# A change to a kernel

A Trainium2 kernel in raw Bass. Each change is traced through the code before it is run; then its result is given, and at the end why.

## The inputs

From the reference program:

~~~python
D_MODEL = 1024
BATCH = 1
SEQ = 256
DEPTH = 2
D_FF = 2816
NORM_EPS = 1e-6
FFN_RES_WEIGHT = 0.5
GM_WIDTH = 512
GM_GROUPS = 4
GM_CHUNK = 128
RET_HEADS = 4
RET_DK = 64
RET_DV = 128
RET_CHUNK = 128
NSA_HEADS = 8
NSA_KV = 2
NSA_REP = NSA_HEADS // NSA_KV
NSA_DH = 64
CMP_LEN = 32
CMP_STRIDE = 16
CMP_HIDDEN = 128
SLC_BLOCK = 64
N_SELECT = 16
WINDOW = 512
Q_BLOCK = 128
N_NSA_BRANCH = 3
N_MIXERS = 3
MIX_WIDTH = 512
IN_SPLITS = (GM_WIDTH, GM_WIDTH, RET_HEADS * RET_DK, RET_HEADS * RET_DK, RET_HEADS * RET_DV, RET_HEADS * RET_DV, NSA_HEADS * NSA_DH, 6 * NSA_KV * NSA_DH, N_NSA_BRANCH * NSA_HEADS)
D_IN = sum(IN_SPLITS)
BIG = 1e9
NEG = -1e30
_first_inputs = first_inputs
_narrow_inputs = first_inputs
GRID_W = 64
HEAD_DIM = 64
BRANCH_WIDTH = 512
N_BRANCHES = 4
FOURIER_GROUPS = 8
FOURIER_GROUP_DIM = BRANCH_WIDTH // FOURIER_GROUPS
GQA_Q_HEADS = 8
GQA_KV_HEADS = 2
MLSTM_HEADS = 4
MLSTM_HEAD_DIM = BRANCH_WIDTH // MLSTM_HEADS
MLSTM_CHUNK = 128
CONV_W = 3
def setup_inputs(seed=0):
    out = dict(first_inputs(seed))
    for name, value in second_inputs(seed + 1).items():
        if name != "x":
            out[name + "_2"] = value
    return out
def setup_inputs(seed=0):
    import zlib
    import numpy as np
    out = dict(_drawn_inputs(seed))
    spreads = {}
    factors = {'norm_mix_g_2': 5.202,
     'qk_norm_g_2': 8.0,
     'mlstm_norm_g_2': 8.0,
     'diff_lambda_2': 3.142,
     'diff_norm_g_2': 8.0,
     'norm_ffn_g_2': 6.305,
     'conv_b_2': 8.0,
     'final_norm_g_2': 2.735}
    for name, (base, spread) in spreads.items():
        noise = np.random.default_rng([zlib.crc32(name.encode()), seed]).standard_normal(out[name].shape)
        drawn = base * np.exp(spread * noise) if base else spread * noise
        out[name] = __import__('jax').numpy.asarray(drawn.astype(out[name].dtype))
    for name, factor in factors.items():
        out[name] = (out[name] * factor).astype(out[name].dtype)
    return out
~~~

## The kernel

This version passes the check below. Parts that the changes do not touch are left out, as marked.

~~~python
import math
from contextlib import ExitStack
import numpy as np
import concourse.bass as bass
from concourse import mybir
F32 = mybir.dt.float32
F32R = mybir.dt.float32r
ALU = mybir.AluOpType
ACT = mybir.ActivationFunctionType
AX = mybir.AxisListType
P = 128
D = 1024
KC = D // P
SEQ = 256
NT = SEQ // P
DEPTH = 2
D_FF = 2816
FFN_PAIRS = D_FF // 256
# ... lines 19 to 22 left out
SLOTS = 5
BW = 512
YC = BW // P
FFN_TILES = 3 * FFN_PAIRS
# ... lines 27 to 48 left out
FCH = D_FF // P
COLS2 = 2 * KC + 4 * FCH + 1
C2_MIX, C2_FFN, C2_CONV, C2_GB = 0, KC, 2 * KC, 2 * KC + 4 * FCH
# ... lines 52 to 54 left out
DIFF_HEADS = 4
class Overlay:
    def __init__(self, nc, ctx, size, name="overlay"):
        self.nc = nc
        self.base = nc.sbuf_base + (-nc.sbuf_base) % 32
        self.size = size
        ctx.enter_context(nc.sbuf_tensor(name, [P, size // 4], F32))
    def at(self, name, offset, shape, dt):
        assert offset % 32 == 0 and offset + 4 * math.prod(shape[1:]) <= self.size, name
        return self.nc.alloc_sbuf_tensor_at(name, shape, dt, offset=self.base + offset)
class Phase:
    def __init__(self, nc, overlay, prefix):
        self.nc, self.overlay, self.prefix, self.ctx = nc, overlay, prefix, ExitStack()
        self.sems, self.bufs, self.end = {}, {}, 0
    def sb(self, name, shape, dt=F32):
        if name not in self.bufs:
            self.bufs[name] = self.overlay.at(self.prefix + name, self.end, shape, dt)
            self.end += -(-4 * math.prod(shape[1:]) // 32) * 32
        return self.bufs[name]
    def sem(self, name):
        if name not in self.sems:
            self.sems[name] = self.ctx.enter_context(self.nc.semaphore(self.prefix + name))
        return self.sems[name]
# ... lines 78 to 83 left out
class Region:
    def __init__(self, ph, size):
        self.ph, self.size = ph, size
        self.base = ph.end
        ph.sb("region", [P, size // 4])
    def at(self, name, offset, shape, dt=F32):
        assert offset + 4 * math.prod(shape[1:]) <= self.size, name
        if name not in self.ph.bufs:
            self.ph.bufs[name] = self.ph.overlay.at(self.ph.prefix + name, self.base + offset, shape, dt)
        return self.ph.bufs[name]
class Core:
    def __init__(self, nc, ctx):
        def sb(name, shape, dt=F32):
# ... lines 97 to 104 stand in the diff
        self.hi = [sb(f"w_hi{i}", [P, TILE], F32R) for i in range(SLOTS)]
        self.ident = sb("ident", [P, P])
        self.neg_half = sb("neg_half", [P, 32])
        self.mean_sq, self.rstd = sb("x_mean_sq", [P, 2, NT, 2]), sb("x_rstd", [P, 2, NT])
        self.bank = [ctx.enter_context(nc.psum_tensor(f"bank{i}", [P, 512], F32)) for i in range(8)]
        sem = lambda name: ctx.enter_context(nc.semaphore(name))
        self.landed = [sem(f"w_landed{i}") for i in range(SLOTS)]
        self.hi_done = [sem(f"w_hi_done{i}") for i in range(SLOTS)]
        self.lo_done = [sem(f"w_lo_done{i}") for i in range(SLOTS)]
        self.used = [sem(f"w_used{i}") for i in range(SLOTS)]
        self.res_ok, self.squared, self.rooted, self.xn_dve, self.xn_act, self.turned, self.hT_hi_ok, self.hT_lo_ok = (
            sem(n) for n in ("x_res_ok", "x_squared", "x_rooted", "xn_dve", "xn_act", "x_turned", "hT_hi_ok",
                             "hT_lo_ok"))
        self.sums, self.roots, self.norms, self.convs = 0, 0, 0, 0
    def rsqrt(self, pool, out, mean_square, sem, before):
        pool.tensor_scalar(out, mean_square, EPS, None, ALU.add).then_inc(sem, 1)
        pool.wait_ge(sem, before + 1)
        n = mean_square.shape[-1]
        pool.tensor_tensor(out, out, self.neg_half[:, 0:n], ALU.pow).then_inc(sem, 1)
class Ring:
    def __init__(self, k, tiles):
        self.k, self.tiles, self.places, self.signals = k, tiles, [], []
        self.loaded = self.hi = self.lo = 0
# ... lines 128 to 132 left out
        self.slot = [n % SLOTS for n in range(len(self.places))]
        self.nth, self.before = [], []
# ... lines 135 to 140 left out
    def loads_to(self, sp, n):
        for m in range(self.loaded, min(n, len(self.places))):
            slot, at = self.slot[m], self.places[m]
            if self.before[m]:
                sp.wait_ge(self.k.used[slot], self.before[m])
            sp.dma_start(self.k.raw[slot][:], self.tiles[at:at + 1].rearrange("a p n -> (a p) n")
                         ).then_inc(self.k.landed[slot], 16)
            self.loaded = m + 1
    def hi_to(self, act, n):
        k = self.k
        for m in range(self.hi, min(n, len(self.places))):
            slot = self.slot[m]
            act.wait_ge(k.landed[slot], 16 * self.nth[m])
            act.activation(k.hi[slot][:], k.raw[slot][:], ACT.Copy).then_inc(k.hi_done[slot], 1)
            self.hi = m + 1
    def lo_to(self, dve, n):
        k = self.k
        for m in range(self.lo, min(n, len(self.places))):
            slot = self.slot[m]
            dve.wait_ge(k.hi_done[slot], self.nth[m])
            dve.tensor_tensor(k.lo[slot][:], k.raw[slot][:], k.hi[slot][:].bitcast(F32), ALU.subtract
                              ).then_inc(k.lo_done[slot], 1)
            self.lo = m + 1
    def ready(self, pe, n):
        pe.wait_ge(self.k.lo_done[self.slot[n]], self.nth[n])
    def wait_used(self, eng, n, signal):
        eng.wait_ge(self.k.used[self.slot[n]], self.before[n] + signal)
class Link:
    def __init__(self, eng, sem):
        self.eng, self.sem, self.n = eng, sem, 0
    def __call__(self, ins):
        self.n += 1
        ins.then_inc(self.sem, 1)
        self.eng.wait_ge(self.sem, self.n)
# ... lines 175 to 179 left out
class Sum:
    def __init__(self, k, beside=None):
        self.k, self.halves = k, halves_of(k.sums, beside)
        k.sums += 2
    def made(self, t, n):
        return self.k.res_ok, 2 * self.halves[t] + n + 1
class Root:
    def __init__(self, k, sq, made, beside=None):
        self.k, self.sq, self.made, self.halves = k, sq, made, halves_of(k.roots, beside)
        q = k.roots // 2 % 2
        k.roots += 2
        self.ms, self.out = k.mean_sq[:, q], k.rstd[:, q]
# ... lines 192 to 211 left out
class RowScale:
    def __init__(self, k, root, grow, grow_in, beside):
        self.k, self.root, self.grow, self.grow_in = k, root, grow, grow_in
        self.sum = Sum(k, beside)
# ... lines 216 to 223 left out
class Norm:
    def __init__(self, k, root, gain, banks, xn):
        self.k, self.root, self.gain, self.xn, self.q = k, root, gain, xn, k.norms
        self.banks = [k.bank[b] for b in banks]
        k.norms += 1
# ... lines 229 to 271 left out
class Join:
    def __init__(self, k, end, add, roots, scale, norm):
        self.k, self.end, self.add, self.roots, self.scale, self.norm = k, end, add, roots, scale, norm
# ... lines 275 to 298 left out
ALL = slice(0, SEQ)
def features_major(pe, k, slot, half, out, ts=ALL, ready=None):
    for c in range(KC):
        if ready is not None:
            ready(c)
        at = c * 256 + half * P
        last = three_passes(pe, out, (k.hi[slot][:, at:at + P], k.lo[slot][:, at:at + P]),
                            (k.hT_hi[:, c, ts], k.hT_lo[:, c, ts]), c == 0, c == KC - 1)
    return last
def tokens_major(pe, k, slot, t, out, ready=None):
    for c in range(KC):
        if ready is not None:
            ready(c)
        w = slice(c * 256, c * 256 + out.shape[-1])
# ... lines 313 to 328 stand in the diff
        self.cv = [r.at(f"ffn_conv{j}", at + 2048 + 1024 * j, [P, SEQ]) for j in range(2)]
# ... lines 330 to 335 stand in the diff
        self.first = [r.at(f"ffn_first{j}", at + 8192 + 4096 * j, [P, NT, 256]) for j in range(2)]
        self.which, self.first_ok, self.first_mm = which, *([ph.sem(f"ffn_{n}{j}") for j in range(2)]
# ... lines 338 to 344 stand in the diff
        return self.n0 + (3 * i - 1 + j if i else j)
    def down_at(self, i):
        return self.n0 + (3 * i + 4 if i < FFN_PAIRS - 1 else 3 * i + 2)
    def up(self, pe, i, j):
# ... lines 349 to 366 stand in the diff
    def turn(self, pe, j):
        pe.wait_ge(self.first_ok[j], self.which + 1)
        for half in range(2):
            for t in range(NT):
                last = pe.transpose(self.ab0[j][:, half * SEQ + t * P:half * SEQ + (t + 1) * P],
                                    self.first[j][:, t, half * P:(half + 1) * P], self.k.ident[:])
        last.then_inc(self.first_mm[j], 1)
    def down(self, pe, i, t, j):
        k, slot = self.k, self.k.ring.slot[self.down_at(i)]
# ... lines 376 to 382 left out
    def tensor(self, pe, following):
        k, N = self.k, FFN_PAIRS
        used = lambda i: k.used[k.ring.slot[self.down_at(i)]]
# ... lines 386 to 390 left out
        for i in range(1, N):
# ... lines 392 to 396 left out
            if i < N - 1:
                k.ring.ready(pe, self.down_at(i - 1))
                for j in range(2):
                    pe.wait_ge(self.glo_done[j], self.base + i)
                    for t in range(NT):
                        last = self.down(pe, i - 1, t, j)
                last.then_inc(used(i - 1), 1)
        for t in range(NT):
            for i in (N - 2, N - 1):
                k.ring.ready(pe, self.down_at(i))
                for j in range(2):
                    pe.wait_ge(self.glo_done[j], self.base + i + 1)
                    if following is not None and t == 1 and i == N - 1 and j == 1:
                        following.tensor(pe, 0)
                    last = self.down(pe, i, t, j)
                if t or i == N - 1:
                    last.then_inc(used(i), 1)
    def scalar(self, act):
# ... lines 415 to 421 stand in the diff
            self.activate(act, 0, j)
        for j in range(2):
# ... lines 424 to 455 stand in the diff
            self.k.ring.wait_used(act, self.down_at(i - 2), 1)
        act.activation(self.g_hi[i % 2][j][:], self.g[j][:], ACT.Copy).then_inc(self.ghi_done[j], 1)
    def vector(self, dve):
        ring = self.k.ring
        ring.lo_to(dve, self.n0 + SLOTS - 1)
        for j in range(2):
            self.combine(dve, 0, j)
        ring.lo_to(dve, self.n0 + SLOTS)
# ... lines 464 to 478 stand in the diff
            dve.scalar_tensor_tensor(out=cv[:, 1:SEQ], in0=a[:, 0:SEQ - 1], scalar=tap[:, 0:1], in1=cv[:, 1:SEQ],
                                     op0=ALU.mult, op1=ALU.add).then_inc(self.conv1[j], 1)
            dve.wait_ge(self.conv1[j], self.conv_base + i + 1)
# ... lines 482 to 490 stand in the diff
                          ).then_inc(self.glo_done[j], 1)
    def add(self, dve, t):
        k = self.k
        k.ring.wait_used(dve, self.down_at(FFN_PAIRS - 1), 1 + t)
        for n in range(2):
            xs = k.x[:, t, n * 512:(n + 1) * 512]
            dve.scalar_tensor_tensor(out=xs, in0=self.acc[t][n][:], scalar=self.res, in1=xs, op0=ALU.mult, op1=ALU.add
                                     ).then_inc(k.res_ok, 1)
class Turn:
    def __init__(self, k, ph, name, y, split, before=None, scale=1.0):
        self.k, self.y, self.before, self.scale = k, y, before, scale
        self.hi, self.lo = split
        self.turned, self.hi_ok, self.lo_ok = (ph.sem(name + n) for n in ("_turned", "_hi_done", "_lo_done"))
# ... lines 504 to 509 left out
    def scalar(self, act):
        if self.before is not None:
            self.k.ring.wait_used(act, *self.before)
        for c in range(YC):
            act.wait_ge(self.turned, c + 1)
            act.activation(self.hi[:, c], self.k.bank[c][:, 0:SEQ], ACT.Copy, scale=self.scale).then_inc(self.hi_ok, 1)
# ... lines 516 to 527 left out
class Fill:
    def __init__(self, k, ph, n0, norm, roles, branches, half_bias, gate, mix, ys):
        self.norm = norm
# ... lines 531 to 551 left out
        self.act_out, self.dve_out, self.gated, self.taken, self.mixed = (ph.sem(n) for n in (
# ... lines 553 to 557 left out
        for u, (n, h, last, group, role) in enumerate(self.units):
# ... lines 559 to 574 left out
        self.n0 = self.units[0][0]
        self.marks = {}
        self.at = {"pe": 0, "act": 0, "dve": 0}
# ... lines 578 to 597 left out
    def product(self, pe, u):
        k = self.k
        n, half, last_half, group, role = self.units[u]
        slot, bank = k.ring.slot[n], self.bank(group)
# ... lines 602 to 605 left out
        if role[0] == "gate":
            features_major(pe, k, slot, half, bank[:, 0:SEQ]).then_inc(k.used[slot], 1)
        elif role[0] == "branch":
# ... lines 609 to 617 left out
            last.then_inc(k.used[slot], 1)
        else:
# ... lines 620 to 623 left out
            if last_half:
                last.then_inc(k.used[slot], 1)
    def out_view(self, group, role):
        bank = self.bank(group)
# ... lines 628 to 634 left out
    def activate(self, act, u):
        k = self.k
        n, half, last_half, group, role = self.units[u]
        if role[0] == "gate":
            b, c = role[1:]
            k.ring.wait_used(act, n, half + 1)
            if b and c % 4 == 0:
                act.wait_ge(self.mixed, self.mix_at[self.half_end[b - 1, c // 4] - 1])
            bias = self.half_bias[:, b * KC + c:b * KC + c + 1] if self.half_bias is not None else 0.0
            act.activation(self.gate[:, c], self.bank(group)[:, 0:SEQ], ACT.Tanh, bias=bias,
                           scale=0.5).then_inc(self.gated, 1)
        elif role[0] != "branch" and last_half and role[3] == "act":
            k.ring.wait_used(act, n, 1)
            func, scale = role[1]
            act.activation(role[2], self.out_view(group, role), func, scale=scale).then_inc(self.act_out, 1)
        if last_half:
            k.ring.hi_to(act, n + SLOTS)
    def combine(self, dve, u):
        k = self.k
        n, half, last_half, group, role = self.units[u]
        if role[0] == "branch":
            b, c = role[1:]
            k.ring.wait_used(dve, n, half + 1)
# ... lines 658 to 674 left out
class Out:
    def __init__(self, k, ph, f, mix_hi, mix_lo, free):
        self.k, self.f, self.mix_hi, self.mix_lo, self.free = k, f, mix_hi, mix_lo, free
        self.mhi_ok, self.mlo_ok = (ph.sem(n) for n in ("mhi_ok", "mlo_ok"))
        self.end = f.out0 + OUT_TILES
        self.sum = Sum(k)
        b = max(b for b, _ in f.half_end)
        self.ends = [f.half_end[b, half] for half in range(2)]
    def product(self, pe, m, j, t):
        k, slot = self.k, self.k.ring.slot[self.f.out0 + m]
# ... lines 685 to 691 left out
    def tensor(self, pe, following):
        k, f = self.k, self.f
        used = lambda m: k.used[k.ring.slot[f.out0 + m]]
# ... lines 695 to 697 left out
        for m in range(2):
# ... lines 699 to 702 left out
            last.then_inc(used(m), 1)
        pe.wait_ge(self.mlo_ok, 2)
        for t in range(NT):
            for m in range(2, OUT_TILES):
# ... lines 707 to 711 left out
                if t or m == OUT_TILES - 1:
                    last.then_inc(used(m), 1)
    def scalar(self, act):
        k, f = self.k, self.f
        for half in range(2):
            f.scalar_to(act, self.ends[half])
            act.wait_ge(f.mixed, f.mix_at[self.ends[half] - 1])
            hs = slice(4 * half, 4 * half + 4)
            act.activation(self.mix_hi[:, hs], f.mix[:, hs], ACT.Copy, scale=0.5).then_inc(self.mhi_ok, 1)
        k.ring.hi_to(act, self.end + 2)
    def vector(self, dve):
        k, f = self.k, self.f
        for half in range(2):
            f.vector_to(dve, self.ends[half])
            dve.wait_ge(self.mhi_ok, half + 1)
# ... lines 727 to 737 left out
class Gmlp:
    G = 4
    def __init__(self, k, ph, f, r, uT, v, split):
        self.k, self.f, self.uT, self.v = k, f, uT, v
        self.y_hi, self.y_lo = split
        self.rows = r.at("gm_rows", 8192, [P, 3 * BW])
        self.wT = r.at("gm_wT", 14336, [P, self.G, P])
        self.yT = r.at("gm_yT", 16384, [P, self.G, SEQ])
        self.st, self.mv = r.at("gm_st", 20480, [P, NT, 6]), r.at("gm_mv", 20544, [P, NT, 2])
        self.rs = r.at("gm_rs", 20576, [P, NT])
        (self.w_in, self.rows_in, self.masked, self.chain, self.rooted, self.mixed, self.v_ok, self.y_ok, self.hi_ok,
         self.lo_ok) = (ph.sem("gm_" + n) for n in ("w_in", "rows_in", "masked", "chain", "rooted", "mixed", "v_ok",
                                                    "y_ok", "hi_ok", "lo_ok"))
# ... lines 751 to 804 left out
    def scalar(self, act):
        self.f.scalar(act, "gm_mix")
        act.wait_ge(self.y_ok, NT)
        act.activation(self.y_hi[:], self.yT[:], ACT.Copy).then_inc(self.hi_ok, 1)
RET_HEADS = 4
SPAN = 3 * P
class Retention:
    def __init__(self, k, ph, f, r, qT, kT, v, gate, decay, split, after):
        self.k, self.f, self.qT, self.kT, self.v, self.gate, self.decay = k, f, qT, kT, v, gate, decay
        self.after = after
        self.rows = r.at("ret_rows", 20608, [P, 2 * BW])
        self.p = [r.at(f"ret_p{j}", 24704 + 1536 * j, [P, SPAN]) for j in range(2)]
        self.st, self.mv = r.at("ret_st", 27776, [P, NT * RET_HEADS, 6]), r.at("ret_mv", 27968, [P, NT * RET_HEADS, 2])
        self.rs = r.at("ret_rs", 28032, [P, NT * RET_HEADS])
        self.y = r.at("ret_y", 28096, [P, NT, BW])
        (self.rows_in, self.s_ok, self.p_ok, self.pv_ok, self.chain, self.var_ok, self.rooted, self.y_ok) = (
            ph.sem("ret_" + n) for n in ("rows_in", "s_ok", "p_ok", "pv_ok", "chain", "var_ok", "rooted", "y_ok"))
        self.turn = Turn(k, ph, "ret", self.y, split)
# ... lines 823 to 903 left out
class Compressed:
    N = 32
    def __init__(self, k, ph, f, r, qT, kcvcT, gates, cbias, y, gmlp, ret):
        N = self.N
        self.k, self.f, self.qT, self.kcvcT, self.gates, self.cbias, self.y = k, f, qT, kcvcT, gates, cbias, y
        self.y_made = (ph.sem("cmp_chain"), 8)
# ... lines 910 to 919 left out
        (self.swap_in, self.small_in, self.w1_in, self.zeroed, self.win_ok, self.hid_mm, self.hid_ok, self.rep_ok,
         self.kc_mm, self.kc_ok, self.sc_mm, self.sc_ok, self.pr_ok, self.pt_mm, self.pt_ok, self.pv_mm, self.chain) = (
            ph.sem("cmp_" + n) for n in (
# ... lines 923 to 1068 left out
class Attention:
    U = 2 * NSA_H
    def __init__(self, k, ph, f, r, qT, kskwT, vsvw, gates, dist, y, split, before, cmp):
        self.k, self.f, self.qT, self.kskwT, self.vsvw, self.gates, self.dist, self.y = (
            k, f, qT, kskwT, vsvw, gates, dist, y)
        self.cmp = cmp
        self.sc, self.pr, self.pT = ([r.at(f"nsa_{n}{j}", at + 1536 * j, [P, SPAN]) for j in range(2)]
                                     for n, at in (("sc", 28928), ("pr", 32000), ("pT", 35072)))
        self.nm, self.sm = r.at("nsa_nm", 38144, [P, self.U, NT]), r.at("nsa_sm", 38272, [P, 2, NT, NSA_H])
        self.tmp = r.at("nsa_tmp", 38400, [P, NT, BW])
        (self.qk_mm, self.sc_ok, self.nm_ok, self.pr_ok, self.pt_mm, self.pt_ok, self.pv_mm, self.chain, self.y_ok,
         self.read_ok) = (ph.sem("nsa_" + n) for n in ("qk_mm", "sc_ok", "nm_ok", "pr_ok", "pt_mm", "pt_ok", "pv_mm",
                                                       "chain", "y_ok", "read_ok"))
        self.turn = Turn(k, ph, "nsa", y, split, before, 0.5)
        self.spans = ((0, P, 0), (P, SPAN, 1))
# ... lines 1084 to 1170 left out
    def scalar(self, act):
# ... lines 1172 to 1180 left out
        def copy(u):
            act.wait_ge(self.pt_mm, u + 1)
            if u >= 2:
                act.wait_ge(self.pv_mm, u - 1)
            act.activation(pT[u % 2][:], self.k.bank[2 + u % 2][:, 0:SPAN], ACT.Copy).then_inc(self.pt_ok, 1)
# ... lines 1186 to 1194 left out
class Fourier:
    def __init__(self, k, ph, f, r, aT, dft_feat, dft_seq, split):
        self.k, self.f, self.aT, self.dft_feat, self.dft_seq = k, f, aT, dft_feat, dft_seq
        self.y_hi, self.y_lo = split
        self.out_bank = [k.bank[b] for b in (4, 5, 0, 1)]
        self.m = r.at("four_m", 26624, [P, NT, YC, 256])
        self.m_mm, self.m_ok, self.y_mm, self.hi_ok, self.lo_ok = (ph.sem("four_" + n) for n in (
            "m_mm", "m_ok", "y_mm", "hi_ok", "lo_ok"))
# ... lines 1203 to 1241 left out
class Gqa:
    NH = 10
    def __init__(self, k, ph, f, r, qkv, rows, cc, ss, split, fourier):
        NH = self.NH
        self.k, self.f, self.qkv, self.rows, self.cc, self.ss, self.fourier = k, f, qkv, rows, cc, ss, fourier
        self.sq, self.qn = r.at("gqa_sq", 11264, [P, NT, 640]), r.at("gqa_qn", 16384, [P, NT, 640])
        self.qT = r.at("gqa_qT", 21504, [P, 5, SEQ])
        self.pr = [r.at(f"gqa_pr{j}", 26624 + 2048 * j, [P, NT, SEQ]) for j in range(2)]
        self.pT = [r.at(f"gqa_pT{j}", 30720 + 2048 * j, [P, 2 * SEQ]) for j in range(2)]
        self.ms, self.rs = r.at("gqa_ms", 34816, [P, NT * NH]), r.at("gqa_rs", 34912, [P, NT * NH])
        self.mx, self.nm = r.at("gqa_mx", 35008, [P, GQA_H, NT]), r.at("gqa_nm", 35072, [P, GQA_H, NT])
        self.sm = r.at("gqa_sm", 35136, [P, NT, GQA_H])
        self.y = r.at("gqa_y", 11264, [P, NT, BW])
        (self.sq_ok, self.ms_ok, self.rooted, self.rope_ok, self.qt_mm, self.qt_ok, self.qk_mm, self.nm_ok, self.pr_ok,
         self.pt_mm, self.pt_ok, self.pv_mm, self.y_ok, self.chain) = (ph.sem("gqa_" + n) for n in (
             "sq_ok", "ms_ok", "rooted", "rope_ok", "qt_mm", "qt_ok", "qk_mm", "nm_ok", "pr_ok", "pt_mm", "pt_ok",
             "pv_mm", "y_ok", "chain"))
        self.turn = Turn(k, ph, "gqa", self.y, split)
    def squares(self, act):
        self.f.scalar(act, "gqa_in")
        act.wait_ge(*self.f.proj_out[self.f.n0 + 2])
        act.activation(self.sq[:], self.qkv[:, :, 0:640], ACT.Square, scale=64 ** -0.5).then_inc(self.sq_ok, 1)
    def scalar(self, act):
        k, f = self.k, self.f
        f.scalar(act, "gqa_qT")
        for c in range(5):
            act.wait_ge(self.qt_mm, c + 1)
            act.activation(self.qT[:, c], k.bank[c][:, 0:SEQ], ACT.Copy).then_inc(self.qt_ok, 1)
        for u in range(GQA_H):
# ... lines 1271 to 1274 left out
            for t in range(NT):
                last = act.activation(self.pr[u % 2][:, t], k.bank[u % 2][:, t * SEQ:(t + 1) * SEQ], ACT.Exp,
                                      bias=self.nm[:, u, t:t + 1], scale=64 ** -0.5,
# ... lines 1278 to 1398 left out
class Mlstm:
    def __init__(self, k, ph, f, r, qT, kT, va, ones, og, gt, gbias, far, rows, split, before, after):
        self.k, self.f, self.qT, self.kT, self.va, self.og, self.gt, self.gbias = k, f, qT, kT, va, og, gt, gbias
        self.ones, self.far, self.rows, self.after = ones, far, rows, after
# ... lines 1403 to 1414 left out
        (self.zeroed, self.nab_ok, self.exp_ok, self.ln_ok, self.rows_ok, self.col_mm, self.col_ok, self.m_mm, self.w_ok,
         self.s_mm, self.p_ok, self.pv_mm, self.h_ok, self.sq_ok, self.ms_ok, self.rooted, self.y_ok, self.chain) = (
            ph.sem("ml_" + n) for n in (
# ... lines 1418 to 1512 left out
    def scalar(self, act):
# ... lines 1514 to 1517 left out
        act.activation(nab[:], nab[:], ACT.Ln, bias=1.0).then_inc(self.ln_ok, 1)
        f.scalar(act, "ml_cols")
        act.wait_ge(self.col_mm, 1)
        cols = k.bank[0][:, 0:32].rearrange("p (x d t h) -> p x d t h", x=2, d=2, t=NT)
        act.activation(self.acol[:], cols[:, 0], ACT.Copy)
        act.activation(self.ecol[:], cols[:, 1], ACT.Exp, scale=-1.0).then_inc(self.col_ok, 1)
        act.wait_ge(self.col_ok, 1)
        for h in range(ML_H):
# ... lines 1526 to 1529 left out
            for d, kc, lo, hi in self.spans:
                last = act.activation(w[h % 2][:, d, lo:hi], k.bank[d][:, lo:hi], ACT.Exp, scale=-1.0,
                                      bias=self.acol[:, d, kc, h:h + 1])
# ... lines 1533 to 1535 left out
        act.activation(self.sq, self.y[:], ACT.Square, scale=P ** -0.5).then_inc(self.sq_ok, 1)
# ... lines 1537 to 1602 left out
class Differential:
    U = 2 * DIFF_HEADS
    def __init__(self, k, ph, f, r, qT, kT, v, dbias, rows, lam0, split, before, after):
        U = self.U
        self.k, self.f, self.qT, self.kT, self.v, self.dbias, self.rows, self.lam0 = k, f, qT, kT, v, dbias, rows, lam0
        self.after = after
# ... lines 1609 to 1617 left out
        (self.dots_ok, self.lexp_ok, self.qk_mm, self.sc_ok, self.nm_ok, self.pr_ok, self.wt_ok, self.wt_mm, self.wT_ok,
         self.pv_mm, self.h_ok, self.sq_ok, self.ms_ok, self.rooted, self.y_ok, self.chain) = (ph.sem("df_" + n) for n in (
# ... lines 1620 to 1625 left out
    def vector(self, dve):
# ... lines 1627 to 1675 left out
        dve.wait_ge(self.pv_mm, DIFF_HEADS)
# ... lines 1677 to 1696 left out
    def scalar(self, act):
# ... lines 1698 to 1708 left out
        def copy(h):
            act.wait_ge(self.wt_mm, h + 1)
            if h >= 2:
                act.wait_ge(self.pv_mm, h - 1)
            act.activation(wT[h % 2][:], k.bank[2 + h % 2][:], ACT.Copy).then_inc(self.wT_ok, 1)
# ... lines 1714 to 1723 left out
        act.activation(self.sq[:], self.y[:], ACT.Square, scale=P ** -0.5).then_inc(self.sq_ok, 1)
        f.scalar(act, "df_y")
        self.turn.scalar(act)
    def tensor(self, pe):
# ... lines 1728 to 1758 left out
        for h in range(DIFF_HEADS + 2):
# ... lines 1760 to 1764 left out
            if 1 <= h <= DIFF_HEADS:
                turn_w(h - 1)
            if h >= 2:
                pv(h - 2)
        f.tensor(pe, 2)
        f.mark("df_ms")
        f.tensor(pe, 3)
        f.mark("df_y")
        pe.wait_ge(self.y_ok, 1)
        self.turn.tensor(pe)
class Start:
    W = 2 * SEQ
# ... lines 1777 to 1783 stand in the diff
        k, w = self.k, self.w
        x = w["x"].rearrange("(t p) d -> p t d", p=P)
        sp.dma_start(k.x[:, 0], x[:, 0]).then_inc(self.x_in[0], 16)
        sp.dma_start(k.ident[:], w["ident"]).then_inc(self.small_in, 16)
        sp.dma_start(self.cols1[:], w["cols1"].rearrange("l p n -> p l n")).then_inc(self.small_in, 16)
        sp.dma_start(self.rel[:], w["rel"]).then_inc(self.rel_in, 16)
        sp.dma_start(self.onehot[:], w["onehot"]).then_inc(self.rel_in, 16)
        k.ring.loads_to(sp, 1)
        sp.dma_start(k.x[:, 1], x[:, 1]).then_inc(self.x_in[1], 16)
        k.ring.loads_to(sp, 5)
        sp.wait_ge(self.copied, DIFF_HEADS)
        sp.dma_start(line_dram.rearrange("h p n -> p h n"), self.line[:]).then_inc(self.line_out, 16)
# ... lines 1796 to 1799 left out
        for h in range(DIFF_HEADS):
            line = bass.AP(line_dram.tensor, h * P * self.W + SEQ - P, [[self.W - 1, P], [1, SPAN]])
            sp.dma_start(shifted[:, h], line).then_inc(bias_in, 16)
# ... lines 1803 to 1809 left out
    def vector(self, dve):
        k, norm = self.k, self.norm
        for h in range(DIFF_HEADS):
            dve.wait_ge(self.made, h + 1)
            dve.tensor_copy(self.line[:, h], k.bank[4 + h][:]).then_inc(self.copied, 1)
# ... lines 1815 to 1820 left out
        k, norm = self.k, self.norm
# ... lines 1822 to 1837 left out
class Middle1:
    def __init__(self, k, ph, r, l, n0, norm, half_bias, tables):
        self.k, self.l, self.n0, self.norm, self.ph = k, l, n0, norm, ph
# ... lines 1841 to 1866 left out
        self.end, self.sum, self.add = self.out.end, self.out.sum, self.out.add
# ... lines 1868 to 1876 left out
        k, l, n0 = self.k, self.l, self.n0
# ... lines 1878 to 1903 left out
class Middle2:
    def __init__(self, k, ph, r, l, n0, norm, cols, rows, lam0, dbias, tables, ones):
        self.k, self.l, self.n0, self.norm, self.ph = k, l, n0, norm, ph
# ... lines 1907 to 1934 left out
        self.end, self.sum, self.add = self.out.end, self.out.sum, self.out.add
# ... lines 1936 to 1981 left out
def program(nc, w, out):
    with ExitStack() as ctx:
        k = Core(nc, ctx)
        sb = lambda name, shape: ctx.enter_context(nc.sbuf_tensor(name, shape, F32))
        sem = lambda name: ctx.enter_context(nc.semaphore(name))
        cols1, half_bias = sb("cols1", [P, DEPTH, COLS1]), sb("half_bias", [P, DEPTH, BRANCHES1 * KC])
        cols2, shifted = sb("cols2", [P, DEPTH, COLS2]), sb("shifted", [P, DIFF_HEADS, SPAN])
        x_in = [sem(f"x_in{t}") for t in range(NT)]
        kept1_in, kept2_in, rows2_in, bias_in, grow_in, ones_ok, stored = (sem(n) for n in (
            "kept1_in", "kept2_in", "rows2_in", "bias_in", "grow_in", "ones_ok", "stored"))
        line_dram = nc.dram_tensor("rel_line", [DIFF_HEADS, P, 2 * SEQ], F32).ap()
        overlay = Overlay(nc, ctx, OVERLAY)
        ring = k.ring = Ring(k, w["tiles"])
        at1, at2 = [], []
        for l in range(DEPTH):
            base = l * STREAM1
# ... lines 1998 to 2000 left out
        for l in range(DEPTH):
            base = BLOCK2_AT + l * STREAM2
# ... lines 2003 to 2005 left out
        ffn = Phase(nc, overlay, "f_")
        p1 = Phase(nc, overlay, "a_")
        decay, dist, cbias = p1.sb("decay", [P, RET_HEADS, SPAN]), p1.sb("dist", [P, SPAN]), p1.sb("cbias", [P, NT * NSA_H, 32])
        p1.end = 15456
        r1 = Region(p1, 47424)
        xn1, sq1 = r1.at("xn", 0, [P, NT, D]), r1.at("sq", 16384, [P, 2, 512])
        xn1m, sq1m = r1.at("xn_m", 16384, [P, NT, D]), r1.at("sq_m", 39040, [P, 2, 512])
        grow1 = r1.at("grow", 8192, [P, D])
        root = Root(k, sq1, lambda t, n: (x_in[t], 16))
        norm = Norm(k, root, cols1[:, 0, C1_FFN1:C1_FFN1 + KC], (2, 3, 6, 7), xn1)
        start = Start(k, r1, w, sem, cols1, half_bias, root, norm, x_in)
        first, mid, second, joins = [], [], [], []
# ... lines 2018 to 2024 stand in the diff
            mid.append(Middle1(k, p1, r1, l, m, norm, half_bias[:, l], (decay, dist, cbias)))
# ... lines 2026 to 2032 stand in the diff
            else:
                scale = RowScale(k, roots[0], grow1, (grow_in, 16), second[l].sum)
                roots.append(Root(k, sq1, scale.sum.made, roots[0]))
                gain = cols2[:, 0, C2_MIX:C2_MIX + KC]
            norm = Norm(k, roots[-1], gain, (2, 3, 6, 7) if l + 1 < DEPTH else (0, 1, 2, 3), xn1)
            joins.append(Join(k, second[l].end, second[l].add, roots, scale, norm))
        p1.ctx.close()
        p2 = Phase(nc, overlay, "b_")
        dft_feat, dft_seq = p2.sb("dft_feat", [P, 256]), p2.sb("dft_seq", [P, NT, 2 * SEQ])
        cc, ss, far = p2.sb("rope_cos", [P, NT, 64]), p2.sb("rope_sin", [P, NT, 64]), p2.sb("far", [P, 2, P])
        va, rows2, lam0 = p2.sb("va", [P, NT, ML_H, VA]), p2.sb("rows2", [P, ROWS2]), p2.sb("lam0", [P, DEPTH, 2])
        r2 = Region(p2, 37024)
        xn2, sq2 = r2.at("xn", 26624, [P, NT, D]), r2.at("sq", 21504, [P, 2, 512])
        xn2m, sq2m = r2.at("xn_m", 0, [P, NT, D]), r2.at("sq_m", 8192, [P, 2, 512])
        grow2 = r2.at("grow", 26624, [P, D])
        mixer, last = [], []
        for l in range(DEPTH):
            cols = cols2[:, l]
            m, b = at2[l]
            mixer.append(Middle2(k, p2, r2, l, m, norm, cols, rows2, lam0[:, l], windows(shifted),
                                 (dft_feat, dft_seq, cc, ss, far, va), (ones_ok, 1)))
# ... lines 2054 to 2060 stand in the diff
            else:
                scale = RowScale(k, root, grow2, (grow_in, 32), last[l].sum)
            joins.append(Join(k, last[l].end, last[l].add, [root], scale, norm))
        p2.ctx.close()
        stages = [s for l in range(DEPTH) for s in (first[l], mid[l], second[l])]
        stages += [s for l in range(DEPTH) for s in (mixer[l], last[l])]
        kept1 = [(decay[:], w["decay"].rearrange("p (h s) -> p h s", h=RET_HEADS)), (dist[:], w["dist"]),
                 (cbias[:], w["cbias"].rearrange("p (a n) -> p a n", n=32)),
                 (cols2[:], w["cols2"].rearrange("l p n -> p l n"))]
        kept2 = [(dft_feat[:], w["dft_feat"]), (dft_seq[:], w["dft_seq"].rearrange("p (t n) -> p t n", t=NT)),
# ... lines 2071 to 2073 left out
        with nc.Block() as block:
# ... lines 2075 to 2080 left out
            def _(sp):
# ... lines 2082 to 2102 left out
                for t in range(NT):
                    for n in range(2):
                        sp.wait_ge(*joins[-1].scale.sum.made(t, n))
# ... lines 2106 to 2121 left out
            def _(pool):
                start.pool(pool)
                for l in range(DEPTH):
# ... lines 2125 to 2127 left out
                    pool.wait_ge(second[l].g_done[0], second[l].base + 1)
# ... lines 2129 to 2132 left out
                for l in range(DEPTH):
                    mixer[l].pool(pool)
                    joins[3 * DEPTH + 2 * l].pool(pool)
                    pool.wait_ge(last[l].g_done[0], last[l].base + 1)
# ... lines 2137 to 2161 left out
        at = np.cumsum([0, 512, 512, 256, 256, 512, 512, 512, 768, 24])
# ... lines 2163 to 2198 left out
def layout2(i):
    streams = []
    for l in range(DEPTH):
        w = i["w_in_2"][l]
        at = np.cumsum([0, 512, 512, 128, 128, 512, 512, 512, 512, 16, 512, 512, 512, 4096])
        a, bq, bk, bv, cq, ck, cv, co, cg, dq, dk, dv, gates = (w[:, s:e] for s, e in zip(at[:-1], at[1:]))
# ... lines 2205 to 2227 left out
    norm = (SEQ * 64) ** -0.5
# ... lines 2229 to 2266 left out
~~~

## The check

Each version is built for the chip and then run in the instruction-level simulator with its race detector on. The run must end, and the outputs must be finite and agree with the reference within bounds. A version can fail by a data race, a semaphore race, a deadlock, NaN or inf, wrong values, a read of memory that it has not written, or a refusal by the build. The simulator fills memory that was never written with NaN and refuses most reads of bytes that still belong to an earlier tile.

## Change 1, to the kernel above

~~~diff
--- before.py
+++ after.py
@@ -97,8 +97,8 @@
             return ctx.enter_context(nc.sbuf_tensor(name, shape, dt))
         self.nc = nc
         self.x = sb("x_res", [P, NT, D])
-        self.hT_hi = sb("hT_hi", [P, KC, SEQ], F32R)
-        self.hT_lo = sb("hT_lo", [P, KC, SEQ], F32R)
+        self.hT = sb("hT", [P, KC, 2, SEQ], F32R)
+        self.hT_hi, self.hT_lo = self.hT[:, :, 0], self.hT[:, :, 1]
         slots = Overlay(nc, ctx, 4 * SLOTS * TILE, "w_slots")
         self.raw = [slots.at(f"w_raw{i}", 4 * TILE * i, [P, TILE], F32) for i in range(SLOTS)]
         self.lo = [slots.at(f"w_lo{i}", 4 * TILE * i, [P, TILE], F32R) for i in range(SLOTS)]
@@ -313,16 +313,21 @@
         last = three_passes(pe, out, (k.hT_hi[:, c, t * P:(t + 1) * P], k.hT_lo[:, c, t * P:(t + 1) * P]),
                             (k.hi[slot][:, w], k.lo[slot][:, w]), c == 0, c == KC - 1)
     return last
+def with_both(pe, k, slot, half, bank):
+    for c in range(KC):
+        at = c * 256 + half * P
+        pe.matmul(bank[:], k.hi[slot][:, at:at + P], k.hT[:, c].rearrange("p a s -> p (a s)"), start=c == 0, stop=False)
+        last = pe.matmul(bank[:, SEQ:2 * SEQ], k.lo[slot][:, at:at + P], k.hT_hi[:, c], start=False, stop=c == KC - 1)
+    return last
 def ffn_places(base):
     N = FFN_PAIRS
     out = [base, base + 1]
     for i in range(1, N):
         out += [base + 2 * i, base + 2 * i + 1, base + 2 * N + i - 1]
     return out + [base + 3 * N - 1]
-FFN_SIGNALS = [1] * (FFN_TILES - 1) + [2]
-FFN_BYTES = 14336
+FFN_SIGNALS = [1, 1] + [2, 2, 1] * (FFN_PAIRS - 1) + [2]
 class Ffn:
-    def __init__(self, k, ph, r, at, n0, which, norm, conv, res):
+    def __init__(self, k, ph, r, at, b_at, n0, which, norm, conv, res):
         self.k, self.n0, self.norm, self.conv, self.res, self.base = k, n0, norm, conv, res, which * FFN_PAIRS
         self.end = n0 + FFN_TILES
         self.s1 = [r.at(f"ffn_act{j}", at + 1024 * j, [P, SEQ]) for j in range(2)]
@@ -330,6 +335,9 @@
         self.g = [r.at(f"ffn_g{j}", at + 4096 + 1024 * j, [P, SEQ]) for j in range(2)]
         self.g_hi, self.g_lo = ([[r.at(f"ffn_g_{n}{i}{j}", at + a + 2048 * i + 1024 * j, [P, SEQ], F32R)
                                   for j in range(2)] for i in range(2)] for n, a in (("hi", 6144), ("lo", 10240)))
+        self.b = [r.at(f"ffn_b{j}", b_at + 1024 * j, [P, SEQ]) for j in range(2)]
+        self.copied, self.summed = ([ph.sem(f"ffn_{n}{j}") for j in range(2)] for n in ("copied", "summed"))
+        self.parts_base = 2 * which * (FFN_PAIRS - 1)
         self.act_done, self.g_done, self.ghi_done, self.glo_done, self.mid_done, self.conv1, self.conv2 = (
             [ph.sem(f"ffn_{n}{j}") for j in range(2)] for n in (
                 "act_done", "g_done", "ghi_done", "glo_done", "mid_done", "conv1", "conv2"))
@@ -338,7 +346,8 @@
                                                             for n in ("first_ok", "first_mm"))
         self.conv_base = k.convs * FFN_PAIRS
         k.convs += conv is not None
-        self.ab, self.ab0 = k.bank[0:2], k.bank[2:4]
+        self.ab = [k.bank[2:4], k.bank[0:2]]
+        self.first_out, self.ab0 = k.bank[0:2], k.bank[4:6]
         self.acc = [k.bank[6:8], k.bank[4:6]]
         self.sum = Sum(k)
     def up_at(self, i, j):
@@ -349,18 +358,20 @@
         k, n = self.k, self.up_at(i, j)
         slot = k.ring.slot[n]
         k.ring.ready(pe, n)
-        if i == 1:
-            pe.wait_ge(self.first_ok[j], self.which + 1)
-        else:
-            pe.wait_ge(self.g_done[j], self.base + i)
+        if i == 1 and j == 1:
+            for first_ok in self.first_ok:
+                pe.wait_ge(first_ok, self.which + 1)
+        elif i > 1:
+            pe.wait_ge(self.summed[j], self.parts(i - 1, 1))
         for half in range(2):
-            last = features_major(pe, k, slot, half, self.ab[j][:, half * SEQ:(half + 1) * SEQ])
-        last.then_inc(k.used[slot], 1)
+            with_both(pe, k, slot, half, self.ab[j][half]).then_inc(k.used[slot], 1)
+    def parts(self, i, half):
+        return self.parts_base + 2 * (i - 1) + half + 1
     def first_up(self, pe, j, t):
         k, n = self.k, self.up_at(0, j)
         slot = k.ring.slot[n]
         k.ring.ready(pe, n)
-        last = tokens_major(pe, k, slot, t, self.ab[j][:, t * 256:(t + 1) * 256],
+        last = tokens_major(pe, k, slot, t, self.first_out[j][:, t * 256:(t + 1) * 256],
                             (lambda c: self.norm.ready(pe, t, c)) if j == 0 else None)
         if t:
             last.then_inc(k.used[slot], 1)
@@ -415,7 +426,7 @@
         k = self.k
         for j in range(2):
             k.ring.wait_used(act, self.up_at(0, j), 1)
-            act.activation(self.first[j][:], self.ab[j][:].rearrange("p (t n) -> p t n", t=NT), ACT.Copy
+            act.activation(self.first[j][:], self.first_out[j][:].rearrange("p (t n) -> p t n", t=NT), ACT.Copy
                            ).then_inc(self.first_ok[j], 1)
             k.ring.hi_to(act, self.n0 + SLOTS - 1 + j)
         for j in range(2):
@@ -424,32 +435,37 @@
             self.split_hi(act, 0, j)
         for i in range(1, FFN_PAIRS):
             for j in range(2):
+                self.copy(act, i, j, 0)
+                k.ring.hi_to(act, self.up_at(i, j) + SLOTS - 1)
                 self.activate(act, i, j)
-                k.ring.hi_to(act, self.up_at(i, j) + SLOTS)
+                self.copy(act, i, j, 1)
                 self.split_hi(act, i, j)
-            if i < FFN_PAIRS - 1:
-                k.ring.hi_to(act, self.up_at(i, 1) + 1 + SLOTS)
+            k.ring.hi_to(act, self.up_at(i, 1) + SLOTS)
+    def copy(self, act, i, j, half):
+        k = self.k
+        k.ring.wait_used(act, self.up_at(i, j), half + 1)
+        if half == 0:
+            act.wait_ge(self.g_done[j], self.base + i)
+        act.activation((self.b if half else self.s1)[j][:], self.ab[j][half][:, SEQ:2 * SEQ], ACT.Copy
+                       ).then_inc(self.copied[j], 1)
     def activate(self, act, i, j):
-        k, at = self.k, self.base + i
+        at, s1, cv = self.base + i, self.s1[j], self.cv[j]
         if i:
-            k.ring.wait_used(act, self.up_at(i, j), 1)
+            act.wait_ge(self.summed[j], self.parts(i, 0))
         else:
             act.wait_ge(self.first_mm[j], self.which + 1)
-        a = self.ab[j] if i else self.ab0[j]
-        if self.conv is None:
             if at:
                 act.wait_ge(self.g_done[j], at)
-            act.activation(self.s1[j][:], a[:, 0:SEQ], ACT.Silu).then_inc(self.act_done[j], 1)
+        a = s1[:] if i else self.ab0[j][:, 0:SEQ]
+        if self.conv is None:
+            act.activation(s1[:], a, ACT.Silu).then_inc(self.act_done[j], 1)
         else:
             if at:
                 act.wait_ge(self.act_done[j], at)
             tap = self.conv[:, 4 * (2 * i + j):4 * (2 * i + j) + 4]
-            act.activation(self.cv[j][:], a[:, 0:SEQ], ACT.Identity, bias=tap[:, 3:4], scale=tap[:, 1:2]
-                           ).then_inc(self.mid_done[j], 1)
+            act.activation(cv[:], a, ACT.Identity, bias=tap[:, 3:4], scale=tap[:, 1:2]).then_inc(self.mid_done[j], 1)
             act.wait_ge(self.conv2[j], self.conv_base + i + 1)
-            if at:
-                act.wait_ge(self.g_done[j], at)
-            act.activation(self.s1[j][:], self.cv[j][:], ACT.Gelu_apprx_tanh).then_inc(self.act_done[j], 1)
+            act.activation(s1[:], cv[:], ACT.Gelu_apprx_tanh).then_inc(self.act_done[j], 1)
     def split_hi(self, act, i, j):
         act.wait_ge(self.g_done[j], self.base + i + 1)
         if i >= 2:
@@ -464,15 +480,21 @@
         for j in range(2):
             self.split_lo(dve, 0, j)
         for i in range(1, FFN_PAIRS):
-            last = i == FFN_PAIRS - 1
             for j in range(2):
+                self.add_parts(dve, i, j, 0)
+                ring.lo_to(dve, self.up_at(i, j) + SLOTS - 2)
+                self.add_parts(dve, i, j, 1)
                 self.combine(dve, i, j)
-                if not (last and j):
-                    ring.lo_to(dve, self.up_at(i, j) + SLOTS - 1)
                 self.split_lo(dve, i, j)
-            ring.lo_to(dve, self.up_at(i, 1) + SLOTS - (1 if last else 0))
+            ring.lo_to(dve, self.up_at(i, 1) + SLOTS - 1)
+        ring.lo_to(dve, self.up_at(FFN_PAIRS - 1, 1) + SLOTS - 1)
+    def add_parts(self, dve, i, j, half):
+        out = (self.b if half else self.s1)[j]
+        dve.wait_ge(self.copied[j], self.parts(i, half))
+        dve.tensor_tensor(out[:], self.ab[j][half][:, 0:SEQ], out[:], ALU.add).then_inc(self.summed[j], 1)
     def combine(self, dve, i, j):
-        at, a, cv = self.base + i, self.ab[j] if i else self.ab0[j], self.cv[j]
+        at, s1, cv = self.base + i, self.s1[j], self.cv[j]
+        a = s1[:] if i else self.ab0[j][:, 0:SEQ]
         if self.conv is not None:
             tap = self.conv[:, 4 * (2 * i + j):4 * (2 * i + j) + 4]
             dve.wait_ge(self.mid_done[j], self.conv_base + i + 1)
@@ -482,9 +504,12 @@
             dve.scalar_tensor_tensor(out=cv[:, 0:SEQ - 1], in0=a[:, 1:SEQ], scalar=tap[:, 2:3], in1=cv[:, 0:SEQ - 1],
                                      op0=ALU.mult, op1=ALU.add).then_inc(self.conv2[j], 1)
         dve.wait_ge(self.act_done[j], at + 1)
+        if i:
+            dve.wait_ge(self.summed[j], self.parts(i, 1))
         if at:
             dve.wait_ge(self.glo_done[j], at)
-        dve.tensor_tensor(self.g[j][:], self.s1[j][:], a[:, SEQ:2 * SEQ], ALU.mult).then_inc(self.g_done[j], 1)
+        dve.tensor_tensor(self.g[j][:], s1[:], self.b[j][:] if i else self.ab0[j][:, SEQ:2 * SEQ], ALU.mult
+                          ).then_inc(self.g_done[j], 1)
     def split_lo(self, dve, i, j):
         dve.wait_ge(self.ghi_done[j], self.base + i + 1)
         dve.tensor_tensor(self.g_lo[i % 2][j][:], self.g[j][:], self.g_hi[i % 2][j][:].bitcast(F32), ALU.subtract
@@ -1777,7 +1802,7 @@
     def __init__(self, k, r, w, sem, cols1, half_bias, root, norm, x_in):
         self.k, self.w, self.cols1, self.half_bias, self.root, self.norm, self.x_in = k, w, cols1, half_bias, root, norm, x_in
         self.rel, self.onehot = r.at("rel", 32768, [32, DIFF_HEADS]), r.at("onehot", 32800, [32, self.W])
-        self.line = r.at("line", 39040, [P, DIFF_HEADS, self.W])
+        self.line = r.at("line", 8192, [P, DIFF_HEADS, self.W])
         self.small_in, self.rel_in, self.made, self.copied, self.filled, self.halved, self.line_out = (
             sem(n) for n in ("small_in", "rel_in", "rel_made", "rel_copied", "filled", "halved", "line_out"))
     def sync(self, sp, line_dram, kept, kept_in, shifted, bias_in):
@@ -2018,7 +2043,7 @@
         for l in range(DEPTH):
             cols = cols1[:, l]
             a, m, b = at1[l]
-            first.append(Ffn(k, ffn, r1, 24704, a, 2 * l, norm, None, 0.5))
+            first.append(Ffn(k, ffn, r1, 24704, 42432, a, 2 * l, norm, None, 0.5))
             root = Root(k, sq1, first[l].sum.made)
             norm = Norm(k, root, cols[:, C1_MIX:C1_MIX + KC], (0, 1, 2, 3), xn1)
             joins.append(Join(k, m, first[l].add, [root], None, norm))
@@ -2026,7 +2051,7 @@
             root = Root(k, sq1m, mid[l].sum.made)
             norm = Norm(k, root, cols[:, C1_FFN2:C1_FFN2 + KC], (4, 5, 6, 7), xn1m)
             joins.append(Join(k, b, mid[l].add, [root], None, norm))
-            second.append(Ffn(k, ffn, r1, 24704, b, 2 * l + 1, norm, None, 0.5))
+            second.append(Ffn(k, ffn, r1, 24704, 42432, b, 2 * l + 1, norm, None, 0.5))
             roots, scale, gain = [Root(k, sq1, second[l].sum.made)], None, None
             if l + 1 < DEPTH:
                 gain = cols1[:, l + 1, C1_FFN1:C1_FFN1 + KC]
@@ -2054,7 +2079,7 @@
             root = Root(k, sq2m, mixer[l].sum.made)
             norm = Norm(k, root, cols[:, C2_FFN:C2_FFN + KC], (4, 5, 6, 7), xn2m)
             joins.append(Join(k, b, mixer[l].add, [root], None, norm))
-            last.append(Ffn(k, ffn, r2, 4096, b, 2 * DEPTH + l, norm, cols[:, C2_CONV:C2_CONV + 4 * FCH], 1.0))
+            last.append(Ffn(k, ffn, r2, 4096, 18432, b, 2 * DEPTH + l, norm, cols[:, C2_CONV:C2_CONV + 4 * FCH], 1.0))
             root, scale, norm = Root(k, sq2, last[l].sum.made), None, None
             if l + 1 < DEPTH:
                 norm = Norm(k, root, cols2[:, l + 1, C2_MIX:C2_MIX + KC], (0, 1, 2, 3), xn2)
~~~

### Trace

1. Hunks in order.
   - `Core`: `hT_hi` and `hT_lo` become views of one `hT` [P, 8, 2, 256].
   - `with_both` is new.
   - `FFN_SIGNALS` becomes `[1, 1] + [2, 2, 1] * 10 + [2]`. `FFN_BYTES` goes.
   - `Ffn.__init__` gains `b_at`, `b`, `copied`, `summed` and `parts_base`.
   - Banks: `ab` = [2,3],[0,1]; `first_out` = 0,1; `ab0` = 4,5; `acc` still [6,7],[4,5].
   - `up` has new waits and signals `used` twice.
   - `scalar`, `copy`, `activate`, `vector`, `add_parts`, `combine`: new order and operands.
   - `Start.line` moves from 39040 to 8192.
   - The `Ffn` calls pass 42432 or 18432.

2. Arithmetic of `with_both`. At c=0 the hi weights multiply [hT_hi | hT_lo] with `start` over 512 columns; then lo weights × hT_hi go to columns 256:512 without start. Left holds hi·hi, right holds hi·lo + lo·hi, and `add_parts` sums them: the same three products. Is the accumulation safe? Each (j, half) has its own bank, so one start clears only its own bits, and the second matmul finds its bits set. The output is 512 fp32, exactly one 2 KiB bank, and the moving operand is 512 wide, the limit. `hT[:, c]` is contiguous in (a s). The left columns never see `stop=True`, but `last_mm` has no observable effect on hardware according to the Trainium skill's PSUM page.

3. The hT size: 8·2·256·4 = 16384 bytes, equal to the two old tensors. Printed uses `k.hT_hi[:, c, ts]` index a 3-D view and stay valid. `Norm`'s own uses are left out.

4. Signal counts. Places are up0, up0, then (up, up, down(i-1)) ten times, then down(10): 2+30+1 = 33. `up` now increments twice per tile. `down(0..8)` increments once, down(9) only at t=1, down(10) at both t. That matches [1,1], [2,2,1]·10, [2].

5. Banks at the start of an Ffn. `first_up` fills banks 0,1. `up(1,0)` writes banks 2,3 with no wait except `ring.ready`; does the norm still read 2,3 (banks (2,3,6,7))? PE passed `self.norm.ready(pe, t, c)` for both t and every c earlier, and its name and use mean hT is complete, so those banks were drained; the body is left out. `up(1,1)` writes 0,1 after both `first_ok`, the ACT reads of `first_out`. `turn(j)` writes bank 4+j after `first_ok[j]`; norm (4,5,6,7) is drained by the same readiness.

6. `ab0` now shares banks 4,5 with `acc[1]`. `down(0)` for t=1, j=0 writes banks 4 and 5 after `ring.ready` and `glo_done[0] >= base+1`. Could `combine(0,1)` still read bank 5? DVE's order is combine(0,0), combine(0,1), `lo_to`, split_lo(0,0), the last giving `glo_done[0]`. The Trainium skill's tensor engine page calls ACT and DVE strict FIFO, and the vector page says the next op does not start until the pipe empties. The read is therefore over. ACT's read of bank 5 precedes `act_done[1]`, which `combine(0,1)` awaited. Closed by queue position.

7. Banks in the steady state. `up(2,0)` waits `summed[0] >= parts(1,1)` = parts_base+2. DVE's adds of both halves are then done, and each awaited the ACT `copied` of that bank. ACT reads bank `ab[j][half]` after `used` half+1; DVE reads it only after `copied`. ACT on half 1 with DVE on half 0 touches different banks. At the end, the next norm may write banks 0..3 after `glo_done[1] >= base+11`, behind all adds.

8. Semaphore values. `copied` is incremented by ACT alone, `summed` by DVE alone. Per j there are 20 per Ffn, `parts_base = 20*which`, and parts(10,1)=20, so the next Ffn starts at 21. `which` runs 0..5 in program order.

9. SBUF hazards, non-conv. `copy(i,j,0)` waits `g_done[j] >= base+i`, so combine(i-1) has finished reading s1 and b. DVE adds in place, ACT waits `summed` parts(i,0), applies Silu in place, gives `act_done`; combine waits this and `summed` parts(i,1). At i=0 the `if at:` wait sits under `else`, so s1 keeps its guard from the preceding Ffn. The add has one PSUM input and one SBUF input: legal.

10. Conv. ACT reads s1 into cv, `mid_done`; DVE reads s1 for two taps, `conv1` then `conv2`; ACT's Gelu overwrites s1 only after `conv2`. DVE's read of its own sum follows `mid_done`, which followed `summed`. The removed `g_done` wait before Gelu is covered for i≥1 by `copy`, for i=0 by the wait in `else`.

11. Ring progress, n0=0. ACT: tiles to 4 at first; i=1: tile 5 at j=0, 6 at j=1, then 7. i=2: 8, 9, 10. Tile 9 reuses the slot of tile 4 = down(0), which PE does before up(2,0). DVE: tile 4 before split_lo(0); i=1: none, 5, then 6; i=2: 7, 8, 9. Does PE's up(2,0) get tile 5? DVE needs add_parts(1,1,0), hence copy(1,1,0), hence the first half of up(1,1): no cycle. down(1) needs tile 7, converted after the copy of up(2,0). up(3,0) needs tile 8, converted after add_parts(2,1,0). ACT reaches that copy after split_hi(2,0), which waits down(0), already done.

12. Last trip, i=10: ups 29, 30, downs 31, 32. ACT converts 32, 33, 34; 33 reuses down(8)'s slot 28, done at PE's i=9. DVE converts 31, 32, 33. The repeated last `lo_to` does nothing. Ends 35 and 34 equal the old ends.

13. Space. r1: b is 42432..44480 < 47424. `sq1m` is 39040..43136, overlapping b; its squares precede the root and norm of the second Ffn, and b is first written after pair 1's matmuls. r2: Ffn 4096..18432, b 18432..20480, before `sq2` at 21504. Left-out middle buffers or prefetches there cannot be checked.

14. `line`: 4·512·4 = 8192 bytes, at 8192..16384, between xn (0..8192) and sq (16384). `gm_rows` and `grow` use those bytes later. Is the outgoing DMA finished? The `shifted` DMAs read `line_dram`, so SP must wait `line_out` before them, presumably in lines 1796-1799, left out; later tile loads on SP follow. The old place overlapped b; the new one does not.

15. Weighing. No fault was found. The riskiest access is `down(0)` into bank 5 under `glo_done[0]`, closed by split_lo(0,0) standing behind combine(0,1) on DVE. What remains is the unseen prefetch at 42432 or 18432, or at `line`'s bytes. The forecast is a pass.

Verdict before the run: it passes the check (chance of passing: 82 in 100).

### Result

The version deadlocked.

~~~text
DeadlockException: Deadlock detected!
simulate(): machine quiescent with 12 timeline(s) still parked — deadlock:
  Core 0: DVE waits for ACT, ACT waits for DVE.
  Core 0: DVE is stuck at I-23864 (TensorTensor, kernel.py:494): f_ffn_copied0 (Sem144) is 81 and must be >= 82. ACT I-20023 (Activation, kernel.py:449) would add 1, but comes 1 instruction after I-20021, where ACT is stuck; 38 more instructions would add to it.
  Core 0: ACT is stuck at I-20021 (Activation, kernel.py:468): f_ffn_conv20 (Sem160) is 1 and must be >= 2. DVE I-23868 (TensorScalarPtr, kernel.py:504) would add 1, but comes 2 instructions after I-23864, where DVE is stuck; 20 more instructions would add to it.
  Core 0: SP is stuck at I-17356 (DMACopy, kernel.py:146): w_used1 (Sem116) is 81 and must be >= 83. PE I-12086 (Matmult, kernel.py:320) would add 1, but comes 16
~~~

## Trying a fix

DVE and ACT wait for each other in `f_ffn_copied0` and `f_ffn_conv20`. With `which` 4, `parts_base` is 80, so 82 is `parts(1, 1)`: DVE stands in `add_parts(dve, 1, 0, 1)`, before `combine`. ACT has given 81 and stands in `activate`, before its Gelu, at `conv2[0]` >= 0 + 1 + 1. Only the second tap in `combine` brings that 2, while 82 comes from `self.copy(act, i, j, 1)`, which the change placed after `activate`. Without conv no such wait exists, so the first four Ffns passed. SP's line, w_used1 81 against 83, is cut off and likely follows from the stall. A repair can issue the second copy before the Gelu's wait. Swapping two lines in `scalar` does this for every pair, both j and both layers, and leaves DVE's order alone.

~~~diff
--- before.py
+++ after.py
@@ -438,6 +438,6 @@
                 self.copy(act, i, j, 0)
                 k.ring.hi_to(act, self.up_at(i, j) + SLOTS - 1)
+                self.copy(act, i, j, 1)
                 self.activate(act, i, j)
-                self.copy(act, i, j, 1)
                 self.split_hi(act, i, j)
             k.ring.hi_to(act, self.up_at(i, 1) + SLOTS)
~~~

The second copy needs only the second half of `up`, which waits for no activation of its own pair. DVE can then finish both sums and reach the taps. `b` is free, since the first copy waited for `g_done[j]`, and the two halves lie in different banks. All counts and sizes stay. The remaining risk is a second fault in block 2, hidden until now: another user of bytes 18432 to 20480, or a left-out bank use. A pass is likely. Chance of passing: 88 in 100.

The patched version passed the check.

The run confirms that with the second copy ahead of `activate` the program ends with agreeing outputs; the patched version was not run on a chip. The patch cures the cycle and keeps the whole change. It also orders more than the fault asks for: the activation now queues behind the second half of `up`, also where `conv` is None and no fault stood. The taps in `combine` could move ahead of the second `add_parts` instead.

## Why change 1 failed

The deciding rule comes from the Trainium skill: ACT and DVE queues are strict FIFO, and an unsatisfiable set of semaphore waits hangs a kernel. A chip would hang too (not run).

Before the change both engines read one bank after `used`. DVE reached the taps after `mid_done` alone, and nothing that ACT issued behind `activate` was needed for them.

The trace in hindsight. Step 10 stopped short. It says "DVE reads s1 for two taps, `conv1` then `conv2`; ACT's Gelu overwrites s1 only after `conv2`". That checks which access is safe, and assumes without checking that DVE can reach the taps. Writing both queues side by side for i = 1 with `conv` set would have shown that it cannot.

Step 11 did ask about a cycle, but followed only the ring tiles and the first-half copy, then wrote "no cycle". With `conv` set that is false: before DVE converts tile 5 it must pass `add_parts(1,0,1)`, and so needs `copy(1,0,1)`, which the step never walked. The forecast of a pass in step 15 rests on this and is false too. Step 8's values are right (20 per FFN, base 20·`which`), but it did not ask whether the 82nd increment can be reached.

Step 6 also leans on the pipe-empty sentence for DVE more firmly than the page it cites, which adds that an op that is not held starts earlier. The run of the patched version shows no fault there.

To carry over. When two in-order engines wait for each other, as after a split into halves with a copy on one and an add on the other, write both queues side by side for every branch, here `conv` set and unset, and check that no wait's increment stands behind an instruction that itself waits for something the waiting engine issues only after that wait.
